# A change to a kernel

A Trainium2 kernel in raw Bass. Each change is traced through the code before it is run; then its result is given, and at the end why.

## The inputs

From the reference program:

~~~python
D_MODEL = 1024
BATCH = 1
SEQ = 512
DEPTH = 1
CHUNK = 64
Q_BLOCK = 64
ROPE_THETA = 500000.0
EPS = 1e-6
A_HEADS = 8
A_HEAD_DIM = 64
A_WIDTH = A_HEADS * A_HEAD_DIM
IDX_HEADS = 16
IDX_DIM = 64
TOPK_MAX = 256
B_HEADS = 4
B_HEAD_DIM = 128
B_WIDTH = B_HEADS * B_HEAD_DIM
CONV_WIDTH = 4
IN_SIZES = (
    A_WIDTH, A_WIDTH, A_WIDTH, A_WIDTH,
    IDX_HEADS * IDX_DIM, IDX_DIM, IDX_HEADS,
    B_WIDTH, B_WIDTH, B_WIDTH, B_WIDTH, B_WIDTH,
    B_HEADS, B_HEADS,
    D_MODEL, D_MODEL,
)
N_IN = sum(IN_SIZES)
kernel_name = 'hybrid_dsa_mlstm_gated_merge'
_drawn_inputs = setup_inputs
def setup_inputs(seed: int = 0) -> dict:
    key = jax.random.key(seed)
    ks = jax.random.split(key, 12)
    f32 = jnp.float32
    x = jax.random.normal(ks[0], (BATCH, SEQ, D_MODEL), f32)
    norm_g = 1.0 + 0.05 * jax.random.normal(ks[1], (DEPTH, D_MODEL), f32)
    w_in = jax.random.normal(ks[2], (DEPTH, D_MODEL, N_IN), f32) * D_MODEL ** -0.5
    conv_w = jax.random.normal(ks[3], (DEPTH, CONV_WIDTH, 2 * B_WIDTH), f32) * CONV_WIDTH ** -0.5
    conv_b = 0.02 * jax.random.normal(ks[4], (DEPTH, 2 * B_WIDTH), f32)
    b_igate = 0.1 * jax.random.normal(ks[5], (DEPTH, B_HEADS), f32)
    b_fgate = 3.0 + 3.0 * jax.random.uniform(ks[6], (DEPTH, B_HEADS), f32)
    head_norm_g = 1.0 + 0.05 * jax.random.normal(ks[7], (DEPTH, B_WIDTH), f32)
    w_branch_a = jax.random.normal(ks[8], (DEPTH, A_WIDTH, D_MODEL), f32) * A_WIDTH ** -0.5
    w_branch_b = jax.random.normal(ks[9], (DEPTH, B_WIDTH, D_MODEL), f32) * B_WIDTH ** -0.5
    w_out = jax.random.normal(ks[10], (DEPTH, D_MODEL, D_MODEL), f32) * D_MODEL ** -0.5
    final_norm_g = 1.0 + 0.05 * jax.random.normal(ks[11], (D_MODEL,), f32)
    return {'x': x, 'norm_g': norm_g, 'w_in': w_in, 'conv_w': conv_w, 'conv_b': conv_b,
            'b_igate': b_igate, 'b_fgate': b_fgate, 'head_norm_g': head_norm_g,
            'w_branch_a': w_branch_a, 'w_branch_b': w_branch_b, 'w_out': w_out,
            'final_norm_g': final_norm_g}
def setup_inputs(seed=0):
    import zlib
    import numpy as np
    out = dict(_drawn_inputs(seed))
    spreads = {}
    factors = {'conv_b': 8.0, 'b_igate': 8.0, 'head_norm_g': 3.752}
    for name, (base, spread) in spreads.items():
        noise = np.random.default_rng([zlib.crc32(name.encode()), seed]).standard_normal(out[name].shape)
        drawn = base * np.exp(spread * noise) if base else spread * noise
        out[name] = __import__('jax').numpy.asarray(drawn.astype(out[name].dtype))
    for name, factor in factors.items():
        out[name] = (out[name] * factor).astype(out[name].dtype)
    return out
~~~

## The kernel

This version passes the check below. Parts that the changes do not touch are left out, as marked.

~~~python
from contextlib import ExitStack
import concourse.bass as bass
from concourse import mybir
ALU = mybir.AluOpType
ACT = mybir.ActivationFunctionType
F32 = mybir.dt.float32
F32R = mybir.dt.float32r
I32 = mybir.dt.int32
P = 128
D_MODEL = 1024
SEQ = 512
CHUNK = 64
EPS = 1e-6
A_HEADS, A_DIM = 8, 64
IDX_HEADS, IDX_DIM = 16, 64
QUAD = 4
LINE = 256
B_HEADS, B_DIM = 4, 128
CONV_WIDTH = 4
# ... lines 20 to 25 stand in the diff
KT = D_MODEL // P
KW = WIDTH // P
SIZES = (("aq", 512), ("ak", 512), ("av", 512), ("az", 512), ("iq", 1024), ("ik", 64), ("iw", 16),
# ... lines 29 to 34 left out
    N_IN += _size
SMALL_A = IDX_DIM + IDX_HEADS
SMALL = SMALL_A + 2 * B_HEADS
# ... lines 38 to 47 stand in the diff
OUT0 = GATE0 + 3 * KT
N_SLOTS = OUT0 + KT
POOL_ROUNDS = (1, 2)
# ... lines 51 to 59 left out
SCORES = [(i, h) for i in (3, 2, 1) for h in range(IDX_HEADS)]
# ... lines 61 to 68 left out
def plan():
    at = {}
    def put(p, *job):
        at.setdefault(p, []).append(job)
# ... lines 73 to 83 stand in the diff
        p = first["av"] + 4 * h
        put(p - 2, "decay_b", h)
        put(p, "kt_b", h)
        put(p, "qk_b", h)
# ... lines 88 to 106 left out
OUT_UNITS = [(i, s, slice(s * WIDTH, (s + 1) * WIDTH)) for i in range(TILES) for s in range(2)][:-1] + \
    [(TILES - 1, 1, slice(WIDTH, WIDTH + WIDTH // 2)), (TILES - 1, 2, slice(WIDTH + WIDTH // 2, 2 * WIDTH))]
SHARE = 640
OA_LO_AT = {first_quarter("az") + 4 * j + 8: j for j in range(TILES - 2)}
LAST_SIDE = ("out_a_chan", TILES - 1)
# ... lines 112 to 118 stand in the diff
    bank, before, order = {}, {}, {}
    for job in [job for p in sorted(SIDE) for job in SIDE[p] if job[0] not in NOT_PE] + [LAST_SIDE]:
        order[job] = len(order)
# ... lines 122 to 136 left out
    at = {}
# ... lines 138 to 154 left out
def hybrid_kernel(nc, x, norm_g, w_in, conv_w, conv_b, b_igate, b_fgate, head_norm_g,
                  w_branch_a, w_branch_b, w_out, final_norm_g, ident_d, rope_d, out):
    ctx = ExitStack()
    with ctx:
        def sem(name):
            return ctx.enter_context(nc.semaphore(name))
# ... lines 161 to 165 left out
        def at(name, shape, dt, offset):
            return nc.alloc_sbuf_tensor_at(name, shape, dt, offset=offset)
# ... lines 168 to 171 left out
        z_norm_b = zone(2048)
        z_a = zone(18432)
        z_b = zone(6144)
        z_c = zone(16384)
        z_e = zone(8192)
        z_d = zone(8192)
        z_h = zone(12288)
# ... lines 179 to 181 left out
        z_g2 = zone(8256)
# ... lines 183 to 188 left out
        def const(name, shape, dt=F32):
            size = 4
            for n in shape[1:]:
                size *= n
            t = at(name, shape, dt, o[0])
            o[0] += (size + 31) // 32 * 32
            assert o[0] <= z_const + 3488
            return t
        ident = const("ident", [P, P])
        rope = const("rope", [P, TILES, 2, ROT])
        norm_col = const("norm_col", [P, KT])
        conv_w_col = const("conv_w_col", [P, 2 * B_HEADS, CONV_WIDTH])
        conv_b_col = const("conv_b_col", [P, 2 * B_HEADS])
        gate_bias = const("gate_bias", [P, 2 * B_HEADS])
        sumsq = const("sumsq", [P, TILES])
        rstd = const("rstd", [P, TILES])
# ... lines 205 to 211 stand in the diff
        m_end = const("m_end", [P, TILES - 1, B_HEADS])
        chunk_w = const("chunk_w", [P, 2 * TILES - 3, B_HEADS])
        en_m = const("en_m", [P, TILES, B_HEADS])
        top8 = const("top8", [P, TILES, 8])
# ... lines 216 to 227 left out
        neg_m = at("neg_m", [B_HEADS, SEQ], F32, z_negm)
# ... lines 229 to 232 left out
        sp = at("sp", [P, 2, SEQ], F32, z_a)
# ... lines 234 to 243 left out
        mask0 = score[:, 0, 2 * P:3 * P]
        x_tok = at("x_tok", [P, TILES, D_MODEL], F32, z_c)
        small_chan = at("small_chan", [SMALL, SEQ], F32, z_c)
# ... lines 247 to 254 stand in the diff
        m_lo = at("m_lo", [P, KT, SEQ], F32R, z_d)
        q_a = at("q_a", [P, TILES, KW, P], F32, z_e)
        q_twice = at("q_twice", [P, 2, 2, A_HEADS // 2, P], F32R, z_f)
# ... lines 258 to 284 left out
        pj = [ctx.enter_context(nc.psum_tensor(f"pj{b}", [P, WIDTH], F32)) for b in range(2)]
        tr = [ctx.enter_context(nc.psum_tensor(f"tr{b}", [P, WIDTH], F32)) for b in range(2)]
        qb = [ctx.enter_context(nc.psum_tensor(f"qb{b}", [P, WIDTH], F32)) for b in range(2)]
        ob = [ctx.enter_context(nc.psum_tensor(f"ob{b}", [P, WIDTH], F32)) for b in range(2)]
# ... lines 289 to 308 left out
        unit_full = sem("unit_full")
        unit_out = sem("unit_out")
# ... lines 311 to 316 left out
        rows_read = sem("rows_read")
# ... lines 318 to 321 left out
        neg_m_made = sem("neg_m_made")
        neg_m_kept = sem("neg_m_kept")
# ... lines 324 to 333 stand in the diff
        relu_made = sem("relu_made")
        relu_used = sem("relu_used")
# ... lines 336 to 406 left out
        def wait_lo(eng, n):
            if n in DVE_SLOTS:
                eng.wait_ge(lo_by_dve, DVE_SLOTS.index(n) + 1)
            else:
                eng.wait_ge(lo_by_pool, sum(1 for m in range(n + 1) if m not in DVE_SLOTS))
        def remainder(eng, n):
            if n in POOL_ROUNDS:
                eng.wait_ge(hi_by_pool, POOL_ROUNDS.index(n) + 1)
            else:
                eng.wait_ge(hi_made, sum(1 for m in range(n + 1) if m not in POOL_ROUNDS))
            m = slot_size(n)
            hi, lo = split_slot(n)
            eng.tensor_tensor(lo[:, 0:m], raw_slot(n)[:, 0:m], hi[:, 0:m].bitcast(F32), ALU.subtract).then_inc(lo_by_dve if n in DVE_SLOTS else lo_by_pool, 1)
        def slot_size(n):
            return KT * SMALL if n == 0 else SLOT
        def bank_of(job):
            return BANKS[RING_OF[job[0]]][BANK[job]]
        def wait_full(eng, job):
            eng.wait_ge(side_done, ORDER[job] + 1)
        def wait_read(eng, job):
            kind = job[0]
            if kind == "small_tok":
                eng.wait_ge(small_copied, 1)
# ... lines 430 to 443 stand in the diff
                eng.wait_ge(sp_made, job[1] + 1)
            elif kind == "kt_b":
                eng.wait_ge(k_tok_made, job[1] + 1)
            elif kind == "state_b":
                eng.wait_ge(state_made, job[1] + 1)
            elif kind == "pv_b":
                eng.wait_ge(cell_made, 2 * job[1] + job[2] + 1)
            elif kind == "qk_a":
                eng.wait_ge(z_made, job[1] + 1)
            elif kind == "probs_chan":
                eng.wait_ge(probs_t_made, job[1] + 1)
            elif kind == "pv_a":
                eng.wait_ge(o_at_made, ATTN[QUAD * job[1]][0] + 1)
            elif kind == "out_a_chan":
                eng.wait_ge(oa_gated, job[1] + 1)
            else:
                eng.wait_ge(o_lo, OUT_ORDER.index(job) + 1)
        def wait_unit_read(eng, u):
            if u >= len(UNITS) + 2 * KT:
                eng.wait_ge(y_added, u - len(UNITS) - 2 * KT + 1)
            elif u >= len(UNITS):
# ... lines 465 to 470 stand in the diff
                eng.wait_ge(bo_scaled, UNITS[u][1] + 1)
            elif UNITS[u][0] in ("bz", "az"):
                eng.wait_ge(zt_made, u - UNIT[("bz", 0)] + 1)
            else:
                eng.wait_ge(unit_out, u + 1)
        def wait_slot_used(eng, n):
            if n < N_SMALL_SLOTS:
                eng.wait_ge(unit_full, 1)
            elif n < GATE0:
                g, q = divmod(n - N_SMALL_SLOTS, 4)
                if q < 3:
                    eng.wait_ge(slot_used, 3 * g + q + 1)
                else:
                    eng.wait_ge(unit_full, max(u for u, v in enumerate(UNITS) if v[0] == GROUPS[g]) + 1)
            elif n < OUT0:
                c, q = divmod(n - GATE0, 3)
                if q < 2:
                    eng.wait_ge(unit_full, len(UNITS) + 2 * c + q + 1)
                else:
                    eng.wait_ge(branch_full, 2 * c + 2)
        def part(job, e):
# ... lines 492 to 505 stand in the diff
                return []
            n = group_slot(g) + 4
            if g in ("iq0", "iq1"):
# ... lines 509 to 517 left out
        def _(sp):
# ... lines 519 to 522 left out
            for j in range(TILES):
                sp.dma_start(x_tok[:, j, :], x_t[:, j, :]).then_inc(x_in[j], 16)
            def load(n):
                r = raw_place(n)
                if RAW <= n < LATE0:
                    wait_lo(sp, n - RAW)
# ... lines 529 to 540 left out
                elif n < OUT0:
                    c, q = divmod(n - GATE0, 3)
                    dst = raw.rearrange("p (k n) -> p k n", n=P)
                    if q < 2:
                        col = COL["ga" if q == 0 else "gb"] + c * P
                        sp.dma_start(dst, w_in_k[:, :, col:col + P]).then_inc(raw_in[r], 16)
                    else:
                        sp.dma_start(dst[:, 0:KW, :], wa_k[:, :, c * P:(c + 1) * P]).then_inc(raw_in[r], 16)
                        sp.dma_start(dst[:, KW:2 * KW, :], wb_k[:, :, c * P:(c + 1) * P]).then_inc(raw_in[r], 16)
                else:
                    k = n - OUT0
                    sp.dma_start(raw, w_out[k * P:(k + 1) * P, :]).then_inc(raw_in[r], 16)
            for n in range(LATE0):
                if n == OUT0:
                    wait_full(sp, LAST_SIDE)
# ... lines 556 to 558 left out
                if n == RAW - 1:
                    sp.dma_start(rope[:, :, :, :], rope_d.rearrange("(t p) a d -> p t a d", p=P)).then_inc(late_in, 16)
                    sp.dma_start(gate_bias[:, 0:B_HEADS], b_igate.partition_broadcast(P)).then_inc(late_in, 16)
                    sp.dma_start(gate_bias[:, B_HEADS:2 * B_HEADS], b_fgate.partition_broadcast(P)).then_inc(late_in, 16)
                    sp.dma_start(conv_b_col[:, :], conv_b).then_inc(late_in, 16)
                    sp.dma_start(conv_w_col[:, :, :], conv_w).then_inc(late_in, 16)
                if n == group_slot("ak"):
                    sp.wait_ge(neg_m_made, 1)
# ... lines 567 to 576 stand in the diff
            sp.wait_ge(branch_full, 2 * KT)
            sp.dma_start(final_row[:, :], final_norm_g.partition_broadcast(P)).then_inc(final_row_in, 16)
            out_t = out.rearrange("(t p) d -> p t d", p=P)
            for i in range(TILES):
                sp.wait_ge(y_scaled, i + 1)
                sp.dma_start(out_t[:, i, 0:SHARE], y_norm[:, i % 2, 0:SHARE]).then_inc(stored[i % 2], 16)
            for b in range(2):
                sp.wait_ge(stored[b], 32 * TILES // 2)
# ... lines 585 to 589 left out
        def _(pool):
# ... lines 591 to 595 left out
            pool.memset(one_col[:, :], 1.0)
            pool.memset(eps_col[:, 0:1], EPS)
            pool.memset(eps_col[:, 1:2], 4 * EPS).then_inc(eps_made, 1)
# ... lines 599 to 604 stand in the diff
                    pool.wait_ge(lo_by_pool, sum(1 for m in range(group_slot("bz") + 1) if m not in DVE_SLOTS))
                    for e in range(2):
                        other = slice((1 - e) * A_DIM, (2 - e) * A_DIM)
                        pool.memset(q_lo[other, :, e, :, :].bitcast(F32), 0.0).then_inc(q_lo_zeroed, 1)
                        pool.wait_ge(q_lo_zeroed, e + 1)
                if p in SPLIT_AT:
                    i = SPLIT_AT[p]
                    for e in range(2):
                        same = slice(e * A_DIM, (e + 1) * A_DIM)
                        pool.wait_ge(q_hi_made, 2 * i + e + 1)
                        hi = q_twice[same, i % 2, e, :, :]
                        pool.tensor_tensor(q_lo[same, i % 2, e, :, :], q_a[same, i, :, :],
# ... lines 617 to 622 stand in the diff
                        d = decay[:, h % 2, :].rearrange("p (c t) -> p c t", t=P)
                        pool.affine_select(out=d, in_=d, compare_op=ALU.is_ge, fill=0.0, base=0,
                                           pattern=[[0, TILES], [1, P]], channel_multiplier=-1).then_inc(decay_cut, 1)
# ... lines 626 to 631 left out
            def inverse_root():
                pool.wait_ge(b_var_made, TILES)
                mean, var = mean_var[:, :, :, 0], mean_var[:, :, :, 1]
                r, half, t = b_rstd[:, :, :], b_mean_neg[:, :, :], root_t[:, :, :]
# ... lines 636 to 645 left out
                pool.tensor_tensor(half, t, r, ALU.mult).then_inc(b_shift, 1)
            def gated_cell(j):
# ... lines 648 to 650 left out
                pool.tensor_tensor(ring, ring, cell[:, j, :, 0:B_DIM], ALU.mult).then_inc(gated_b_made, 1)
# ... lines 652 to 685 left out
        def _(act):
            steps = [0]
            def link(ins):
                steps[0] += 1
                ins.then_inc(act_step, 1)
                act.wait_ge(act_step, steps[0])
# ... lines 692 to 702 left out
            def round_slot(n):
# ... lines 704 to 709 left out
                act.activation(split_slot(n)[0][:, 0:m], raw_slot(n)[:, 0:m], ACT.Copy).then_inc(hi_made, 1)
# ... lines 711 to 718 left out
            def job_side(job):
                kind = job[0]
                if kind == "ik_chan":
                    wait_full(act, job)
                    act.activation(ik_hi[:, :], bank_of(job)[:, :], ACT.Copy).then_inc(ik_hi_made, 1)
                elif kind == "small_tok":
                    act.wait_ge(gate_in, 1)
                    link(act.activation(gate_t[:, :, :], gate_t[:, :, :], ACT.Exp, scale=-1.0))
                    act.activation(gate_t[:, :, :], gate_t[:, :, :], ACT.Ln, bias=one_col[:, 0:1])\
                        .then_inc(gate_ln, 1)
# ... lines 729 to 743 stand in the diff
                        act.activation(hi, src, ACT.Copy).then_inc(part_hi_made, 1)
                elif kind == "score":
                    s = job[1]
                    i, h = SCORES[s]
                    w = (i + 1) * P
                    wait_full(act, job)
                    if s >= RELUS:
                        act.wait_ge(relu_used, s - RELUS + 1)
# ... lines 752 to 773 left out
                elif kind == "kt_b":
# ... lines 775 to 780 left out
                    for c in range(TILES - 1):
                        ins = act.activation(k_tok[:, h % 2, c, :], bank_of(job)[:, c * P:(c + 1) * P], ACT.Copy,
                                             scale=chunk_w[:, c, h:h + 1])
                    ins.then_inc(k_tok_made, 1)
# ... lines 785 to 790 stand in the diff
                elif kind == "qk_a":
                    s = job[1]
# ... lines 793 to 797 left out
                elif kind in ("out_a_chan", "out_b_chan"):
                    j = job[1]
                    if kind == "out_a_chan":
                        act.wait_ge(oa_gated, j + 1)
                        act.activation(oa_hi[:, :, j * P:(j + 1) * P], o_at[:, j, :, :], ACT.Copy).then_inc(o_hi, 1)
# ... lines 803 to 807 left out
            def evacuate(u):
                g, j = UNITS[u]
                src = pj[u % 2]
                done = unit_out
# ... lines 812 to 818 stand in the diff
                        wait_full(act, old)
                    act.activation(stage[:, n % 2, :], src[:, :], ACT.Copy).then_inc(done, 1)
                elif g in CHAN_GROUPS:
                    b = j + (0 if g == "bq" else B_HEADS)
                    if b == 0:
                        wait_full(act, ("stage_chan", len(STAGED) - 1))
# ... lines 825 to 827 left out
                    act.activation(conv_acc[:, b % 2, :], src[:, :], ACT.Identity,
                                   scale=conv_w_col[:, b, CONV_WIDTH - 1:CONV_WIDTH],
                                   bias=conv_b_col[:, b:b + 1]).then_inc(done, 1)
                elif g == "bv":
# ... lines 832 to 837 stand in the diff
                    if n >= 2 + TILES:
                        act.wait_ge(zt_made, n - 1 - TILES)
                    dst = src if g == "bo" else gate_ring[n % 2]
                    act.activation(dst[:, :], src[:, :], ACT.Tanh, scale=0.5).then_inc(gate_t_made, 1)
            def split_queries(i):
                if i == 0:
# ... lines 844 to 850 stand in the diff
                        .then_inc(q_hi_made, 1)
                for e in range(2):
                    same, other = slice(e * A_DIM, (e + 1) * A_DIM), slice((1 - e) * A_DIM, (2 - e) * A_DIM)
                    act.activation(q_twice[other, i % 2, e, :, :], q_a[same, i, :, :], ACT.Copy)\
# ... lines 855 to 907 left out
            for m, (i, piece, cols) in enumerate(OUT_UNITS):
# ... lines 909 to 914 left out
                if cols.stop == D_MODEL:
# ... lines 916 to 921 left out
                    half = y_norm[:, i % 2, SHARE:D_MODEL]
# ... lines 923 to 927 left out
        def _(dve):
            steps = [0]
            def link(ins):
                steps[0] += 1
                ins.then_inc(dve_step, 1)
                dve.wait_ge(dve_step, steps[0])
# ... lines 934 to 953 left out
            def rotate(dst, src, tmp, cos, sin):
                link(dve.tensor_tensor(tmp[..., 0:HALF], src[..., HALF:ROT], sin[..., 0:HALF], ALU.mult))
                link(dve.tensor_tensor(tmp[..., HALF:ROT], src[..., 0:HALF], sin[..., HALF:ROT], ALU.mult))
                link(dve.tensor_tensor(dst[..., 0:ROT], src[..., 0:ROT], cos, ALU.mult))
# ... lines 958 to 963 stand in the diff
                                bank_of(job)[:, 0:TILES * SMALL].rearrange("p (t n) -> p t n", n=SMALL))\
                    .then_inc(small_copied, 1)
                dve.wait_ge(small_copied, 1)
                link(dve.tensor_tensor(gate_x[:, :, :], small_tok[:, :, SMALL_A:SMALL],
                                       gate_bias[:, :].unsqueeze(1).to_broadcast([P, TILES, 2 * B_HEADS]), ALU.add))
                absolute(gate_t[:, :, :], gate_x[:, :, B_HEADS:2 * B_HEADS]).then_inc(gate_in, 1)
                link(rotate(small_tok[:, :, 0:ROT], small_tok[:, :, 0:ROT], small_t[:, :, :],
                            rope[:, :, 0, :], rope[:, :, 1, :]))
                link(dve.tensor_copy(ik_twice[:, :, 0:IDX_DIM], small_tok[:, :, 0:IDX_DIM]))
# ... lines 973 to 1000 stand in the diff
                i, h = SCORES[s]
                w = (i + 1) * P
# ... lines 1003 to 1007 left out
                else:
                    dve.wait_ge(relu_used, s)
                    ins = dve.scalar_tensor_tensor(out=acc, in0=ob[s % RELUS][:, 0:w], scalar=wt, in1=acc,
                                                   op0=ALU.mult, op1=ALU.add)
                ins.then_inc(relu_used, 1)
                if h == IDX_HEADS - 1:
                    dve.wait_ge(relu_used, s + 1)
# ... lines 1015 to 1022 left out
            def conv(b):
                u = UNIT[("bq", 0)] + b
                dve.wait_ge(unit_out, u + 1)
                for t in range(CONV_WIDTH - 1):
                    late = CONV_WIDTH - 1 - t
                    acc = conv_acc[:, b % 2, late:SEQ]
                    ins = dve.scalar_tensor_tensor(
# ... lines 1030 to 1034 left out
            def job_side(job):
                kind = job[0]
                if kind == "small_tok":
                    small(job)
                elif kind == "gate_rows":
# ... lines 1040 to 1055 stand in the diff
                elif kind == "qk_b":
                    h = job[1]
                    wait_full(dve, job)
# ... lines 1059 to 1061 left out
                    dve.scalar_tensor_tensor(out=sp[:, h % 2, :], in0=bank_of(job)[:, :], scalar=float(B_DIM) ** -0.5,
                                             in1=decay[:, h % 2, :], op0=ALU.mult, op1=ALU.mult).then_inc(sp_made, 1)
                    dve.wait_ge(e_row_made, h + 1)
                    dve.scalar_tensor_tensor(out=q_e[:, h % 2, :], in0=qk_b[:, h, P:SEQ], scalar=float(B_DIM) ** -0.5,
                                             in1=e_row[:, h % 2, :], op0=ALU.mult, op1=ALU.mult).then_inc(q_e_made, 1)
# ... lines 1067 to 1074 left out
                elif kind == "state_b":
# ... lines 1076 to 1082 left out
                    for c in range(1, TILES - 1):
                        ins = dve.scalar_tensor_tensor(out=state[:, h % 2, c, :], in0=state[:, h % 2, c - 1, :],
# ... lines 1085 to 1116 left out
                elif kind in ("out_a_chan", "out_b_chan"):
                    j = job[1]
                    src = bank_of(job)[:, :].rearrange("p (b t) -> p b t", t=P)
                    if kind == "out_a_chan":
                        dve.wait_ge(o_at_made, j + 1)
                        wait_full(dve, job)
                        dve.scalar_tensor_tensor(out=o_at[:, j, :, :], in0=src, scalar=0.5, in1=o_at[:, j, :, :],
                                                 op0=ALU.mult, op1=ALU.mult).then_inc(oa_gated, 1)
                    else:
                        dve.wait_ge(o_hi, OUT_ORDER.index(job) + 1)
# ... lines 1127 to 1130 left out
            def oa_remainder(j):
                dve.wait_ge(oa_gated, j + 1)
                dve.wait_ge(o_hi, TILES + j + 1)
                dve.tensor_tensor(oa_lo[:, :, j * P:(j + 1) * P], o_at[:, j, :, :],
                                  oa_hi[:, :, j * P:(j + 1) * P].bitcast(F32), ALU.subtract).then_inc(o_lo, 1)
            def cell_scale():
                wait_read(dve, ("pv_b", B_HEADS - 1, 1))
                dve.wait_ge(en_made, 1)
                link(absolute(den[:, :, :], cell[:, :, :, B_DIM]))
                link(dve.tensor_tensor(den[:, :, :], den[:, :, :], en_m[:, :, :], ALU.max))
# ... lines 1141 to 1147 stand in the diff
                    src = pj[u % 2][:, :].rearrange("p (h d) -> p h d", d=A_DIM)
                    cos = rope[:, j, 0, :].unsqueeze(1).to_broadcast([P, A_HEADS, ROT])
                    sin = rope[:, j, 1, :].unsqueeze(1).to_broadcast([P, A_HEADS, ROT])
                    rotate_from_bank(st, src, cos, sin).then_inc(rotated, 1)
# ... lines 1152 to 1155 left out
                elif g == "bo":
# ... lines 1157 to 1164 left out
                    dve.tensor_tensor(c, gate, c, ALU.mult).then_inc(bo_scaled, 1)
                elif g in ("bz", "az"):
# ... lines 1167 to 1172 left out
                    ins = dve.scalar_tensor_tensor(out=ring, in0=gate_ring[n % 2][:, :], scalar=1.0,
# ... lines 1174 to 1206 left out
            for c in range(KT):
# ... lines 1208 to 1214 left out
                for s in range(2):
# ... lines 1216 to 1223 left out
                    bank = (qb if s == 0 else ob)[c % 2]
# ... lines 1225 to 1232 left out
            for m, (i, piece, cols) in enumerate(OUT_UNITS):
# ... lines 1234 to 1248 left out
                ins = dve.tensor_tensor(y_norm[:, i % 2, cols], y_tok[:, i % 2, cols], final_row[:, cols], ALU.mult)
# ... lines 1250 to 1258 left out
        def _(pe):
# ... lines 1260 to 1264 left out
            def w_part(n, a, b):
                hi, lo = split_slot(n)
# ... lines 1267 to 1279 left out
            def side(job):
# ... lines 1281 to 1283 left out
                bank = bank_of(job)
                if BEFORE[job] is not None:
                    wait_read(pe, BEFORE[job])
                if kind == "small_tok":
                    wait_unit_read(pe, 0)
                    for j in range(TILES):
                        ins = pe.transpose(bank[:, j * SMALL:(j + 1) * SMALL], small_chan[:, j * P:(j + 1) * P],
                                           ident[0:SMALL, 0:SMALL])
                elif kind == "ik_chan":
                    pe.wait_ge(ik_ready, 1)
                    for j in range(TILES):
# ... lines 1295 to 1310 stand in the diff
                    for b in range(4):
                        ins = pe.transpose(bank[:, b * P:(b + 1) * P], stage[:, n % 2, b * P:(b + 1) * P], ident[:, :])
                elif kind == "score":
# ... lines 1314 to 1318 left out
                    if s in (0, 8, 24, 40):
                        wait_read(pe, ("stage_chan", STAGED.index(("iq0" if h < 8 else "iq1", i))))
# ... lines 1321 to 1335 left out
                elif kind == "state_b":
                    h = job[1]
                    wait_read(pe, ("kt_b", h))
                    if h == 0:
                        pe.wait_ge(v_ones_made, 1)
                        pe.wait_ge(relu_used, len(SCORES))
# ... lines 1342 to 1344 left out
                elif kind == "pv_b":
# ... lines 1346 to 1349 left out
                    for c in (2 * g, 2 * g + 1):
                        cols = slice((c % 2) * (B_DIM + 1), (c % 2 + 1) * (B_DIM + 1))
                        ins = pe.matmul(bank[:, cols], sp[:, h % 2, c * P:(c + 1) * P], v_b[:, c, h, :],
                                        start=True, stop=(c == 0))
                        if c:
                            ins = pe.matmul(bank[:, cols], q_e[:, h % 2, (c - 1) * P:c * P], state[:, h % 2, c - 1, :],
                                            start=False, stop=True)
                elif kind == "qk_a":
                    s = job[1]
# ... lines 1359 to 1365 stand in the diff
                        pe.wait_ge(q_lo_made, 2 * (i + 1))
                    e, b = h % 2, h // 2
                    pe.matmul(bank[:, 0:w], q_twice[:, i % 2, e, b, :], k_parts[:, e, b, 0:w], start=True, stop=False)
# ... lines 1369 to 1374 left out
                elif kind == "pv_a":
# ... lines 1376 to 1378 left out
                    for d in range(0, QUAD, 2):
                        b = (h + d) // 2
                        for j in range(i + 1):
                            for e in range(2):
                                same = slice(e * A_DIM, (e + 1) * A_DIM)
# ... lines 1384 to 1393 left out
            for u, (g, j) in enumerate(UNITS):
                bank = pj[u % 2]
                if u >= 2:
                    wait_unit_read(pe, u - 2)
                if g == "small":
# ... lines 1399 to 1403 left out
                    ins.then_inc(unit_full, 1)
                    continue
                units = [v for v in UNITS if v[0] == g]
                for q in range(4):
                    n = group_slot(g) + q
                    if (g, j) == units[0]:
# ... lines 1410 to 1416 stand in the diff
                        ins = three(bank[:, :], a, b, k == 0, k == KT - 1)
                    if q == 3:
                        ins.then_inc(unit_full, 1)
# ... lines 1420 to 1423 left out
            for c in range(KT):
                for s in range(2):
# ... lines 1426 to 1431 left out
                    ins.then_inc(unit_full, 1)
# ... lines 1433 to 1438 left out
                for s, (hi, lo) in enumerate(((ob_hi, ob_lo), (oa_hi, oa_lo))[::-1]):
                    if c >= 2:
                        pe.wait_ge(sig_used, 2 * (c - 2) + s + 1)
                    bank = (qb if s == 0 else ob)[c % 2]
# ... lines 1443 to 1446 left out
            def out_part(m, ks):
                i, piece, cols = OUT_UNITS[m]
# ... lines 1449 to 1451 left out
                bank = pj[out_bank(m)][:, 0:cols.stop - cols.start]
# ... lines 1453 to 1482 left out
        args.append(nc.dram_tensor(name, a.shape, mybir.dt.from_np(a.dtype), kind="ExternalInput").ap())
# ... lines 1484 to 1498 left out
~~~

## The check

Each version is built for the chip and then run in the instruction-level simulator with its race detector on. The run must end, and the outputs must be finite and agree with the reference within bounds. A version can fail by a data race, a semaphore race, a deadlock, NaN or inf, wrong values, a read of memory that it has not written, or a refusal by the build. The simulator fills memory that was never written with NaN and refuses most reads of bytes that still belong to an earlier tile.

## Change 1, to the kernel above

~~~diff
--- before.py
+++ after.py
@@ -20,6 +20,7 @@
 TOPK = min(256, SEQ // 4)
 ROPE_THETA = 500000.0
 ROT = A_DIM // 4
+ROWS = 64
 HALF = ROT // 2
 WIDTH = 512
 TILES = SEQ // P
@@ -38,10 +39,12 @@
 GROUPS = ("iq0", "iq1", "aq", "ak", "bq", "bk", "bv", "av", "bo", "bz", "az")
 GROUP_COL = {"iq0": COL["iq"], "iq1": COL["iq"] + WIDTH, **{n: COL[n] for n in GROUPS[2:]}}
 CHAN_GROUPS = ("bq", "bk")
+TURNED = ("aq", "ak")
 UNITS = [("small", 0)] + [(g, j) for g in GROUPS for j in ((3, 2, 1) if g in ("iq0", "iq1") else range(TILES))]
 UNIT = {u: n for n, u in enumerate(UNITS)}
 N_IQ = 6
-STAGED = [u for u in UNITS if u[0] in ("iq0", "iq1", "aq", "ak")]
+STAGED = [u for u in UNITS if u[0] in ("iq0", "iq1")]
+TURNS = [(g, b) for g in TURNED for b in range(KW)]
 SLOT = 1024
 N_SMALL_SLOTS = 1
 GATE0 = N_SMALL_SLOTS + 4 * len(GROUPS)
@@ -73,11 +76,18 @@
     first = {g: first_quarter(g) for g in GROUPS}
     put(first["iq0"], "small_tok")
     put(first["iq0"] + 3, "ik_chan")
-    put(first["iq0"] + 8, "gate_rows", 1)
-    put(first["iq0"] + 8, "gate_rows", 0)
+    put(first["iq0"] + 8, "gate_rows")
     put(first["iq1"] + 3, "gate_cols")
     for n, u in enumerate(STAGED):
         put(4 * UNIT[u] + 4 + 2, "stage_chan", n)
+    for k in range(4):
+        put(first["ak"] + k, "swap", k)
+        put(first["ak"] + 8 + 3 * 7 + k, "swap", KW + k)
+    for m in range(len(TURNS)):
+        p = first["ak"] + 6 + 7 * m
+        put(p, "turn", m)
+        if TURNS[m][0] == "ak":
+            put(p + 3, "parts", m - KW)
     for s in range(len(SCORES)):
         put(score_place(s), "score", s)
     for h in range(B_HEADS):
@@ -112,7 +122,7 @@
 RING_OF = {"small_tok": "tr", "ik_chan": "tr", "gate_rows": "tr", "gate_cols": "tr", "stage_chan": "tr",
            "probs_chan": "tr", "out_a_chan": "tr", "out_b_chan": "tr",
            "score": "q", "qk_b": "q", "qk_a": "q", "pv_b": "o", "pv_a": "o", "kt_b": "tr", "state_b": "o"}
-NOT_PE = ("scales_in", "scales", "decay_b")
+NOT_PE = ("scales_in", "scales", "decay_b", "swap", "turn", "parts")
 def fills():
     n = {"tr": 0, "q": 0, "o": 0}
     last = {}
@@ -205,7 +215,6 @@
         idx_w = const("idx_w", [P, TILES, IDX_HEADS])
         gate_x = const("gate_x", [P, TILES, 2 * B_HEADS])
         gate_t = const("gate_t", [P, TILES, B_HEADS])
-        gate_l = const("gate_l", [P, TILES, 2 * B_HEADS])
         one_col = const("one_col", [P, 1])
         eps_col = const("eps_col", [P, 2])
         gate_tok = const("gate_tok", [P, 2, TILES, B_HEADS])
@@ -247,8 +256,15 @@
         small_tok = at("small_tok", [P, TILES, SMALL], F32, z_c + 2048)
         ik_twice = at("ik_twice", [P, TILES, P], F32, z_c + 4096)
         f_row = at("f_row", [B_HEADS, SEQ], F32, z_c + 6144)
-        a_row = at("a_row", [B_HEADS, SEQ], F32, z_c + 8192)
-        nm_row = at("nm_row", [B_HEADS, SEQ], F32, z_c + 10240)
+        max_row = at("max_row", [B_HEADS, SEQ], F32, z_c + 8192)
+        two_rows = at("two_rows", [ROWS, SEQ], F32, z_h + 10240)
+        a_row, nm_row = two_rows[0:B_HEADS, :], two_rows[32:32 + B_HEADS, :]
+        gate_l = at("gate_l", [P, TILES, P], F32, z_norm_b)
+        cos_t = at("cos_t", [P, SEQ], F32, z_a + 14336)
+        sin_t = at("sin_t", [P, SEQ], F32, z_a + 16384)
+        swapped = at("swapped", [P, KW, SEQ], F32, z_d)
+        raw_chan = [at("q_raw", [P, KW, SEQ], F32, z_g2), at("k_raw", [P, KW, SEQ], F32, z_a)]
+        k_chan = at("k_chan", [P, KW, SEQ], F32, z_g2)
         small_t = at("small_t", [P, TILES, ROT], F32, z_c + 12288)
         k_parts = at("k_parts", [P, 2, A_HEADS // 2, SEQ], F32R, z_c)
         m_hi = at("m_hi", [P, KT, SEQ], F32R, z_c)
@@ -324,10 +340,17 @@
         neg_m_spread = sem("neg_m_spread")
         gate_tok_made = sem("gate_tok_made")
         en_made = sem("en_made")
+        blank_made = sem("blank_made")
+        rope_made = sem("rope_made")
+        swap_in = sem("swap_in")
+        sin_made = sem("sin_made")
+        cos_made = sem("cos_made")
+        turned = sem("turned")
+        k_hi_made = sem("k_hi_made")
+        k_lo_made = sem("k_lo_made")
         rotated = sem("rotated")
         part_hi_made = sem("part_hi_made")
         part_lo_made = sem("part_lo_made")
-        q_a_turned = sem("q_a_turned")
         q_hi_made = sem("q_hi_made")
         q_lo_made = sem("q_lo_made")
         q_doubled = sem("q_doubled")
@@ -430,14 +453,12 @@
             elif kind == "ik_chan":
                 eng.wait_ge(ik_lo_made, 1)
             elif kind == "gate_rows":
-                eng.wait_ge(rows_read, 2 - job[1])
+                eng.wait_ge(rows_read, 2)
+                eng.wait_ge(rope_made, 4)
             elif kind == "gate_cols":
                 eng.wait_ge(gate_tok_made, 1)
             elif kind == "stage_chan":
-                if STAGED[job[1]][0] == "aq":
-                    eng.wait_ge(q_a_turned, job[1] - N_IQ + 1)
-                else:
-                    eng.wait_ge(part_lo_made, 2 * part_unit(job) + 2)
+                eng.wait_ge(part_lo_made, 2 * job[1] + 2)
             elif kind == "score":
                 eng.wait_ge(relu_made, job[1] + 1)
             elif kind == "qk_b":
@@ -465,6 +486,8 @@
                 eng.wait_ge(sig_made, u - len(UNITS) + 1)
             elif UNITS[u] in STAGED:
                 eng.wait_ge(rotated, STAGED.index(UNITS[u]) + 1)
+            elif UNITS[u] in TURNS:
+                eng.wait_ge(cos_made, TURNS.index(UNITS[u]) + 1)
             elif UNITS[u][0] in CHAN_GROUPS:
                 eng.wait_ge(conv_done, u - UNIT[("bq", 0)] + 1)
             elif UNITS[u][0] == "bo":
@@ -492,14 +515,14 @@
             g, j = STAGED[job[1]]
             same, other = slice(e * A_DIM, (e + 1) * A_DIM), slice((1 - e) * A_DIM, (2 - e) * A_DIM)
             src = bank_of(job)[same, :].rearrange("p (b t) -> p b t", t=P)
-            if g == "ak":
-                cols = slice(j * P, (j + 1) * P)
-                return src, k_parts[same, e, :, cols], k_parts[other, e, :, cols]
             b0 = 0 if g == "iq0" else 4
             cols = slice((j - 1) * P, j * P)
             return src, iq_parts[same, e, b0:b0 + 4, cols], iq_parts[other, e, b0:b0 + 4, cols]
-        def part_unit(job):
-            return job[1] if job[1] < N_IQ else job[1] - TILES
+        def k_part(b, e):
+            same, other = slice(e * A_DIM, (e + 1) * A_DIM), slice((1 - e) * A_DIM, (2 - e) * A_DIM)
+            return k_chan[same, b, :], k_parts[same, e, b, :], k_parts[other, e, b, :]
+        def turned_rows(g, b):
+            return (q_a[:, :, b, :] if g == "aq" else k_chan[:, b, :].rearrange("p (t n) -> p t n", n=P))
         def unit_slots(u):
             g, j = UNITS[u]
             if g == "small":
@@ -567,10 +590,11 @@
                     sp.dma_start(neg_m_d, neg_m[:, :]).then_inc(neg_m_kept, 16)
                 if n == group_slot("ak") + 1:
                     sp.wait_ge(neg_m_kept, 16)
+                    wait_full(sp, ("gate_cols",))
                     for h in range(B_HEADS):
                         sp.dma_start(neg_m_all[:, h, :], neg_m_d[h].partition_broadcast(P)).then_inc(neg_m_spread, 16)
                 if n == group_slot("bo"):
-                    sp.wait_ge(relu_used, len(SCORES))
+                    wait_full(sp, ("gate_rows",))
                     sp.dma_start(norm_b_row[:, :], head_norm_g.partition_broadcast(P)).then_inc(norm_row_in, 16)
             wait_slot_used(sp, OUT0 - 2)
             sp.dma_start(x_again[:, :, :], x_t).then_inc(x_again_in, 16)
@@ -599,6 +623,11 @@
             pool.memset(mask0, 0.0).then_inc(pool_step, 1)
             pool.wait_ge(pool_step, 1)
             pool.memset(mask0[0:CHUNK, CHUNK:P], MASKED).then_inc(pool_step, 1)
+            pool.memset(gate_l[:, :, :], 0.0)
+            pool.memset(two_rows[:, :], 0.0)
+            pool.memset(cos_t[:, :], 1.0)
+            pool.memset(sin_t[:, :], 0.0)
+            pool.memset(swapped[:, :, :], 0.0).then_inc(blank_made, 1)
             def side(p):
                 if p == first_quarter("bo"):
                     wait_full(pool, ("pv_b", B_HEADS - 1, 1))
@@ -617,6 +646,16 @@
                                            hi.bitcast(F32), ALU.subtract).then_inc(q_lo_made, 1)
                         pool.wait_ge(q_lo_made, 2 * i + e + 1)
                 for job in SIDE.get(p, []):
+                    if job[0] == "turn":
+                        m = job[1]
+                        g, b = TURNS[m]
+                        pool.wait_ge(rope_made, 4)
+                        pool.wait_ge(swap_in, 64 * (TURNED.index(g) + 1))
+                        pool.tensor_tensor(swapped[:, b, :], swapped[:, b, :], sin_t[:, :], ALU.mult).then_inc(sin_made, 1)
+                        pool.wait_ge(sin_made, m + 1)
+                        pool.wait_ge(cos_made, m + 1)
+                        part = swapped[:, b, :].rearrange("p (t n) -> p t n", n=P)
+                        pool.tensor_tensor(turned_rows(g, b), turned_rows(g, b), part, ALU.add).then_inc(turned, 1)
                     if job[0] == "decay_b":
                         h = job[1]
                         pool.wait_ge(decay_made, h + 1)
@@ -729,15 +768,30 @@
                 elif kind == "gate_cols":
                     act.wait_ge(gate_tok_made, 1)
                     act.activation(en_m[:, :, :], gate_tok[:, 1, :, :], ACT.Exp).then_inc(en_made, 1)
-                elif kind == "stage_chan" and STAGED[job[1]][0] == "aq":
-                    j = STAGED[job[1]][1]
+                elif kind == "gate_rows":
+                    act.wait_ge(blank_made, 1)
                     wait_full(act, job)
-                    act.activation(q_a[:, j, :, :],
-                                   bank_of(job)[:, :].rearrange("p (b t) -> p b t", t=P), ACT.Copy)\
-                        .then_inc(q_a_turned, 1)
+                    for first, dst in ((64, cos_t), (96, sin_t)):
+                        for rows in (slice(0, ROT), slice(A_DIM, A_DIM + ROT)):
+                            act.activation(dst[rows, :], bank_of(job)[first:first + ROT, :], ACT.Copy)\
+                                .then_inc(rope_made, 1)
+                elif kind == "swap":
+                    n, k = divmod(job[1], 4)
+                    act.wait_ge(unit_out, UNIT[(TURNED[n], KW - 1)] + 1)
+                    if n:
+                        act.wait_ge(turned, KW * n)
+                    e, half = divmod(k, 2)
+                    to, src = A_DIM * e + HALF * half, A_DIM * e + HALF * (1 - half)
+                    act.dma_start(swapped[to:to + HALF, :, :], raw_chan[n][src:src + HALF, :, :]).then_inc(swap_in, 16)
+                elif kind == "parts":
+                    b = job[1]
+                    if b == 0:
+                        act.wait_ge(gate_tok_made, 1)
+                    act.wait_ge(turned, KW + b + 1)
+                    for e in range(2):
+                        src, hi, _ = k_part(b, e)
+                        act.activation(hi, src, ACT.Copy).then_inc(k_hi_made, 1)
                 elif kind == "stage_chan":
-                    if STAGED[job[1]] == ("ak", 0):
-                        act.wait_ge(gate_tok_made, 1)
                     wait_full(act, job)
                     for e in range(2):
                         src, hi, _ = part(job, e)
@@ -785,6 +839,8 @@
                 elif kind == "pv_b":
                     h, g = job[1:]
                     wait_full(act, job)
+                    if (h, g) == (0, 0):
+                        act.wait_ge(k_lo_made, 2 * KW)
                     act.activation(cell[:, 2 * g:2 * g + 2, h, :],
                                    bank_of(job)[:, 0:2 * (B_DIM + 1)].rearrange("p (c d) -> p c d", d=B_DIM + 1),
                                    ACT.Copy).then_inc(cell_made, 1)
@@ -812,7 +868,9 @@
                 act.wait_ge(unit_full, u + 1)
                 if g == "small":
                     act.activation(small_chan[:, :], src[0:SMALL, :], ACT.Copy).then_inc(done, 1)
-                elif g in ("iq0", "iq1", "aq", "ak"):
+                elif g in TURNED:
+                    act.activation(raw_chan[TURNED.index(g)][:, j, :], src[:, :], ACT.Copy).then_inc(done, 1)
+                elif g in ("iq0", "iq1"):
                     n = STAGED.index((g, j))
                     if n >= 2:
                         old = ("stage_chan", n - 2)
@@ -832,6 +890,8 @@
                     act.activation(v_b[:, j, :, 0:B_DIM], src[:, :].rearrange("p (h d) -> p h d", d=B_DIM), ACT.Copy)\
                         .then_inc(done, 1)
                 elif g == "av":
+                    if j == 0:
+                        act.wait_ge(turned, len(TURNS))
                     act.activation(v_a[:, j, :], src[:, :], ACT.Copy).then_inc(done, 1)
                 else:
                     n = 4 * ("bo", "bz", "az").index(g) + j
@@ -844,7 +904,7 @@
                     wait_full(act, ("pv_b", B_HEADS - 1, 1))
                 if i >= 2:
                     wait_full(act, ("qk_a", A_HEADS * (i - 1) - 1))
-                act.wait_ge(q_a_turned, i + 1)
+                act.wait_ge(turned, KW)
                 for e in range(2):
                     same = slice(e * A_DIM, (e + 1) * A_DIM)
                     act.activation(q_twice[same, i % 2, e, :, :], q_a[same, i, :, :], ACT.Copy)\
@@ -958,6 +1018,7 @@
                 return dve.tensor_tensor(dst[..., 0:ROT], dst[..., 0:ROT], tmp, ALU.add)
             def absolute(dst, src):
                 return dve.scalar_tensor_tensor(out=dst, in0=src, scalar=-1.0, in1=src, op0=ALU.mult, op1=ALU.max)
+            log_f = gate_l[:, :, 32:32 + B_HEADS]
             def small(job):
                 wait_full(dve, job)
                 dve.tensor_copy(small_tok[:, :, :],
@@ -973,28 +1034,26 @@
                 dve.tensor_copy(ik_twice[:, :, IDX_DIM:P], small_tok[:, :, 0:IDX_DIM]).then_inc(ik_ready, 1)
                 dve.tensor_scalar(idx_w[:, :, :], small_tok[:, :, IDX_DIM:SMALL_A], float(IDX_HEADS) ** -0.5,
                                   None, ALU.mult)
+                dve.wait_ge(blank_made, 1)
+                dve.tensor_copy(gate_l[:, :, 64:P].rearrange("p t (a d) -> p t a d", d=32)[:, :, :, 0:ROT], rope[:, :, :, :])
                 link(dve.tensor_copy(gate_l[:, :, 0:B_HEADS], gate_x[:, :, 0:B_HEADS]))
-                link(dve.tensor_scalar(gate_l[:, :, B_HEADS:], gate_x[:, :, B_HEADS:], 0.0, None, ALU.min))
+                link(dve.tensor_scalar(log_f, gate_x[:, :, B_HEADS:], 0.0, None, ALU.min))
             def forget_log():
                 dve.wait_ge(gate_ln, 1)
-                dve.tensor_tensor(gate_l[:, :, B_HEADS:], gate_l[:, :, B_HEADS:], gate_t[:, :, :], ALU.subtract)\
+                dve.tensor_tensor(log_f, log_f, gate_t[:, :, :], ALU.subtract)\
                     .then_inc(gate_logs, 1)
             def rows(job):
-                if job[1] == 1:
-                    return
-                li, lf = ("gate_rows", 0), ("gate_rows", 1)
-                wait_full(dve, li)
-                ones = one_col[0:B_HEADS, 0:1].to_broadcast([B_HEADS, SEQ])
-                dve.tensor_tensor_scan(f_row[:, :], ones, bank_of(lf)[0:B_HEADS, :], 0.0, ALU.mult, ALU.add)\
+                wait_full(dve, job)
+                ones = one_col[32:32 + B_HEADS, 0:1].to_broadcast([B_HEADS, SEQ])
+                dve.tensor_tensor_scan(f_row[:, :], ones, bank_of(job)[32:32 + B_HEADS, :], 0.0, ALU.mult, ALU.add)\
                     .then_inc(rows_read, 1)
                 dve.wait_ge(rows_read, 1)
-                dve.tensor_tensor(a_row[:, :], bank_of(li)[0:B_HEADS, :], f_row[:, :], ALU.subtract)\
+                dve.tensor_tensor(a_row, bank_of(job)[0:B_HEADS, :], f_row[:, :], ALU.subtract)\
                     .then_inc(rows_read, 1)
                 dve.wait_ge(rows_read, 2)
-                link(dve.tensor_tensor_scan(nm_row[:, :], a_row[:, :], a_row[:, :], 0.0, ALU.max, ALU.max))
-                dve.tensor_scalar(neg_m[:, :], nm_row[:, :], -1.0, None, ALU.mult).then_inc(neg_m_made, 1)
-                dve.wait_ge(neg_m_made, 1)
-                dve.scalar_tensor_tensor(out=nm_row[:, :], in0=nm_row[:, :], scalar=-1.0, in1=f_row[:, :],
+                link(dve.tensor_tensor_scan(max_row[:, :], a_row, a_row, 0.0, ALU.max, ALU.max))
+                dve.tensor_scalar(neg_m[:, :], max_row[:, :], -1.0, None, ALU.mult).then_inc(neg_m_made, 1)
+                dve.scalar_tensor_tensor(out=nm_row, in0=max_row[:, :], scalar=-1.0, in1=f_row[:, :],
                                          op0=ALU.mult, op1=ALU.subtract).then_inc(rows_ready, 1)
             def score_step(job):
                 s = job[1]
@@ -1040,16 +1099,22 @@
                     rows(job)
                 elif kind == "gate_cols":
                     wait_full(dve, job)
-                    dve.tensor_copy(gate_tok[:, :, :, :].rearrange("p a t h -> p (a t h)"),
-                                    bank_of(job)[:, 0:2 * TILES * B_HEADS]).then_inc(gate_tok_made, 1)
+                    src = bank_of(job)[:, 0:TILES * ROWS].rearrange("p (t a h) -> p a t h", a=2, h=32)
+                    dve.tensor_copy(gate_tok[:, :, :, :], src[:, :, :, 0:B_HEADS]).then_inc(gate_tok_made, 1)
                 elif kind == "ik_chan":
                     dve.wait_ge(ik_hi_made, 1)
                     dve.tensor_tensor(ik_lo[:, :], bank_of(job)[:, :], ik_hi[:, :].bitcast(F32), ALU.subtract)\
                         .then_inc(ik_lo_made, 1)
-                elif kind == "stage_chan" and STAGED[job[1]][0] != "aq":
+                elif kind == "parts":
+                    b = job[1]
+                    for e in range(2):
+                        src, hi, lo = k_part(b, e)
+                        dve.wait_ge(k_hi_made, 2 * b + e + 1)
+                        dve.tensor_tensor(lo, src, hi.bitcast(F32), ALU.subtract).then_inc(k_lo_made, 1)
+                elif kind == "stage_chan":
                     for e in range(2):
                         src, hi, lo = part(job, e)
-                        dve.wait_ge(part_hi_made, 2 * part_unit(job) + e + 1)
+                        dve.wait_ge(part_hi_made, 2 * job[1] + e + 1)
                         dve.tensor_tensor(lo, src, hi.bitcast(F32), ALU.subtract).then_inc(part_lo_made, 1)
                 elif kind == "score":
                     score_step(job)
@@ -1141,7 +1206,15 @@
                 link(dve.reciprocal(den[:, :, :], den[:, :, :]))
             def unit(u):
                 g, j = UNITS[u]
-                if g in ("iq0", "iq1", "aq", "ak"):
+                if g in TURNED:
+                    if g == "ak" and j == 0:
+                        dve.wait_ge(swap_in, 64)
+                    if (g, j) == ("aq", 0):
+                        dve.wait_ge(rope_made, 4)
+                    dve.wait_ge(unit_out, u + 1)
+                    dve.tensor_tensor(turned_rows(g, j), pj[u % 2][:, :].rearrange("p (t n) -> p t n", n=P),
+                                      cos_t[:, :].rearrange("p (t n) -> p t n", n=P), ALU.mult).then_inc(cos_made, 1)
+                elif g in ("iq0", "iq1"):
                     n = STAGED.index((g, j))
                     dve.wait_ge(unit_out, u + 1)
                     st = stage[:, n % 2, :].rearrange("p (h d) -> p h d", d=A_DIM)
@@ -1295,16 +1368,13 @@
                         ins = pe.transpose(bank[:, j * P:(j + 1) * P], ik_twice[:, j, :], ident[:, :])
                 elif kind == "gate_rows":
                     pe.wait_ge(gate_logs, 1)
-                    c = job[1] * B_HEADS
                     for j in range(TILES):
-                        ins = pe.transpose(bank[0:B_HEADS, j * P:(j + 1) * P], gate_l[:, j, c:c + B_HEADS], ident[:, :])
+                        ins = pe.transpose(bank[:, j * P:(j + 1) * P], gate_l[:, j, :], ident[:, :])
                 elif kind == "gate_cols":
                     pe.wait_ge(rows_ready, 1)
-                    for a, row in enumerate((a_row, nm_row)):
-                        for j in range(TILES):
-                            c = (a * TILES + j) * B_HEADS
-                            ins = pe.transpose(bank[:, c:c + B_HEADS], row[:, j * P:(j + 1) * P],
-                                               ident[0:B_HEADS, 0:B_HEADS])
+                    for j in range(TILES):
+                        ins = pe.transpose(bank[:, j * ROWS:(j + 1) * ROWS], two_rows[:, j * P:(j + 1) * P],
+                                           ident[0:ROWS, 0:ROWS])
                 elif kind == "stage_chan":
                     n = job[1]
                     pe.wait_ge(rotated, n + 1)
@@ -1359,7 +1429,7 @@
                     i, h = ATTN[s]
                     w = (i + 1) * P
                     if s == 0:
-                        wait_read(pe, ("stage_chan", len(STAGED) - 1))
+                        pe.wait_ge(k_lo_made, 2 * KW)
                         pe.wait_ge(q_lo_zeroed, 2)
                     if h == 0:
                         pe.wait_ge(q_doubled, 2 * (i + 1))
@@ -1410,7 +1480,7 @@
                         wait_lo(pe, n)
                     for k in (2 * q, 2 * q + 1):
                         c = (k % 2) * WIDTH
-                        if g in CHAN_GROUPS:
+                        if g in CHAN_GROUPS + TURNED:
                             a, b = w_part(n, c + j * P, c + (j + 1) * P), h_part(k, 0, SEQ)
                         else:
                             a, b = h_part(k, j * P, (j + 1) * P), w_part(n, c, c + WIDTH)
~~~

### Trace

1. Hunks, in order.
- Constants: `ROWS = 64`, `TURNED`, `TURNS` (8 entries). `STAGED` shrinks to the 6 iq units.
- `plan`: one `gate_rows` job; new jobs `swap` 0-7, `turn` 0-7, `parts` 0-3. All three new kinds join `NOT_PE`.
- Tiles: `gate_l` becomes [128,4,128] at `z_norm_b`. `max_row` and `two_rows` are new; `a_row`/`nm_row` are rows 0-3 and 32-35 of `two_rows`. `cos_t`, `sin_t`, `swapped`, `q_raw`, `k_raw`, `k_chan` are new.
- Eight semaphores are added and `q_a_turned` is removed.
- Waits change in `wait_read`, `wait_unit_read`, and the SP loads of `neg_m_all` and `norm_b_row`.
- Pool: five memsets and the turn work. ACT: rope copies, swap DMAs, parts, raw evacuation. DVE: packed gates, cosine product, low parts. PE: packed transposes; aq and ak are produced channel-major.

2. Packed gate transpose. `gate_l` columns 0-3 hold the input gate, 32-35 `log_f`, 64-79 cosine, 96-111 sine. `[..., 64:P]` split by d=32 gives [128,4,2,32]; taking 16 columns matches `rope` [128,4,2,16]. The rest is zero from the Pool memset, and DVE executes `dve.wait_ge(blank_made, 1)` before its first write. PE waits `gate_logs`, raised by the last DVE write. Each transpose fills 128x128, so all 512 columns of the bank are written.

3. Two engines read that bank. Does this collide? DVE reads partitions 32-35 and 0-3; ACT reads 64-79 and 96-111. These are quadrants 1 and 0 against 2 and 3. The Trainium skill's PSUM page says collisions are per bank and 32-partition quadrant, and different quadrants of one bank run clean. Reuse waits for both: `rows_read, 2` and `rope_made, 4`.

4. Gate row operands. The scan takes `one_col[32:36]` and `bank[32:36]`, both starting at quadrant 1, and writes `f_row` at partition 0. The subtraction has both inputs at 0. `max_row` is linked before its readers. The `nm_row` operation now reads `max_row`, not its own output, so dropping `dve.wait_ge(neg_m_made, 1)` removes no needed order. Its two SBUF inputs both start at 0 and its output starts at 32.

5. `gate_cols`: four [64,128] slices give bank columns 0-63, 64-127, 128-191 and 192-255. The `p (t a h) -> p a t h` view with a=2, h=32 picks a in h 0-3 for a=0 and nm for a=1, which matches `gate_tok` [128,2,4,4]. Rows 4-31 and 36-63 are the zeros of `two_rows`, so no unwritten byte is transposed. `wait_full(sp, ("gate_cols",))` keeps the `neg_m_all` load behind PE's read of `two_rows`.

6. Channel-major aq and ak. Stationary columns `c + j*P` and moving `h_part(k, 0, SEQ)` give [128 channels, 512 tokens]. ACT copies to `raw_chan`, then raises `unit_out`; DVE waits for it before reading the same `pj` bank, so the two do not meet there. PE reuses the bank after `cos_made` index+1, which also implies that copy. `TURNS` order aq 0-3, ak 0-3 equals the order of `UNITS`.

7. Rotation arithmetic. For e=0, k=0 copies raw rows 8-15 to swapped 0-7 and k=1 copies 0-7 to 8-15; k=2,3 do the same at 64. This matches the old `rotate`, whose first half used `src[HALF:ROT]` with `sin[0:HALF]`. Rows 16-63 and 80-127 have cosine 1, sine 0 and swapped 0, so those channels pass unchanged. `q_a[:, :, b, :]` has the old [tile, block, token] layout.

8. Swap counts. Four DMAs add 64. Could a second-set increment satisfy the wait for 64? Second-set jobs wait `turned, 4`; each of those turns follows `swap_in, 64`, so the first set is complete before the second starts. The second target is 128, every increment included. ACT passed `blank_made` in its earlier `gate_rows` job, so no swap meets the memset of `swapped`.

9. Deadlock check, as places relative to `first["ak"]`: swaps at 0-3; aq turns at 6, 13, 20, 27; second swaps at 29-32; ak turns at 34, 41, 48, 55; parts at 37, 44, 51, 58; av starts at 64. Each wait points to an earlier place or, one way only, to the same place, as DVE's parts wait for ACT's. DVE's ak 0 needs swaps 0-3; those need aq 3's evacuation. The ACT line placing `evacuate` against side jobs is left out, but swap 0 sits in the following unit's first quarter. No cycle is visible.

10. `z_g2`: `k_chan` overwrites `q_raw`. DVE's first ak write waits `swap_in, 64`, after all reads of `q_raw`. A cell tile of 4*4*129*4 = 8256 bytes would fill this zone; its declaration is omitted. ACT waits `k_lo_made, 8` before writing `cell`. The last low parts follow their high parts, so both readers of `k_chan` are finished.

11. `z_a`: `k_raw` takes bytes 0-8191 and `sp` 0-4095. DVE writes `sp` at place 64 or later, after its parts at 58. That part waited `k_hi_made, 8`, which ACT reaches only after `turned, 8`, which needs `swap_in, 128`. The DMA reads have therefore landed. `turned, 8` also covers the reads of `cos_t` (bytes 14336-16383) and `sin_t` (16384-18431). ACT waits `turned, 8` before `v_a`, protecting `swapped` if they share bytes.

12. `k_parts` still overlays `z_c`. Part 0 waits `gate_tok_made`, past the readers of `max_row` and `f_row`. Inputs of the low-part subtraction both start at 0 or both at 64. High goes to the same half and low to the other, as before. PE waits `k_lo_made, 8` before attention.

13. `q_a`: Pool adds in place after `cos_made` and `sin_made`; ACT's split waits `turned, 4`. Pool's two inputs start at partition 0.

14. `norm_b_row` no longer waits for all scores. `gate_l`'s last read is PE's `gate_rows`, closed by `wait_full(sp, ("gate_rows",))`. Whether another tile shares `z_norm_b`, or whether `z_d`, `z_h` and `z_g2` have early users, stands in omitted declarations and is left undecided.

15. Weighing: the printed lines show no unordered access, bad shape, miscounted semaphore or cycle. The riskiest new access is reuse of `k_raw` and `k_chan` storage, closed by `turned, 8` through `k_hi_made` and by `act.wait_ge(k_lo_made, 2 * KW)`. A race over an unseen alias is the leading alternative. The forecast is a pass.

Verdict before the run: it passes the check (chance of passing: 71 in 100).

### Result

The version passed the check. It also gave the right result on a Trainium2 chip.

## Why change 1 passed

A near version failed with a data race:

~~~text
PsumBankConflict: PSUM bank conflict (core 0): DVE READ(pj0) and the earlier Activation READ(pj0) both use PSUM bank 0, partitions 0-31, and nothing orders them: the earlier instruction is Activation instruction #125 and engine DVE is only synchronized with Activation instructions through #123.
Prior Instruction I-966 : ACT Activation wait:S[unit_full]>=15 out=[dt.float32@k_raw_112_set+1536:[[2048, 128], [1, 512]]] in=[dt.float32@pj0_set:[[512, 128], [1, 512]], 0, 1, 0] func=ActivationFunctionType.Copy  update:S[unit_out]++1
[cut]
~~~

From that version to this one:

~~~diff
--- before.py
+++ after.py
@@ -81,7 +81,7 @@
     for n, u in enumerate(STAGED):
         put(4 * UNIT[u] + 4 + 2, "stage_chan", n)
-    for n, g in enumerate(TURNED):
-        for k in range(4):
-            put(first[g] + 16 + k, "swap", 4 * n + k)
+    for k in range(4):
+        put(first["ak"] + k, "swap", k)
+        put(first["ak"] + 8 + 3 * 7 + k, "swap", KW + k)
     for m in range(len(TURNS)):
         p = first["ak"] + 6 + 7 * m
@@ -488,5 +488,4 @@
                 eng.wait_ge(rotated, STAGED.index(UNITS[u]) + 1)
             elif UNITS[u] in TURNS:
-                eng.wait_ge(unit_out, u + 1)
                 eng.wait_ge(cos_made, TURNS.index(UNITS[u]) + 1)
             elif UNITS[u][0] in CHAN_GROUPS:
@@ -1213,5 +1212,5 @@
                     if (g, j) == ("aq", 0):
                         dve.wait_ge(rope_made, 4)
-                    dve.wait_ge(unit_full, u + 1)
+                    dve.wait_ge(unit_out, u + 1)
                     dve.tensor_tensor(turned_rows(g, j), pj[u % 2][:, :].rearrange("p (t n) -> p t n", n=P),
                                       cos_t[:, :].rearrange("p (t n) -> p t n", n=P), ALU.mult).then_inc(cos_made, 1)
~~~

The easiest break is the bank `pj[u % 2]` of each `aq` and `ak` unit, read by two engines. ACT copies it to `raw_chan`; DVE multiplies it by `cos_t`. Both cover all partitions, so reads alone collide. In this version DVE executes `dve.wait_ge(unit_out, u + 1)`, and ACT's copy raises `unit_out` on completion. PE then reuses the bank after `cos_made`, which implies the copy, so PE needs no wait of its own on `unit_out`.

The near version had `dve.wait_ge(unit_full, u + 1)`. That count releases ACT and DVE together. Its message names the pair: DVE READ(pj0) against the Activation READ(pj0) that writes `k_raw` at +1536 and waits `unit_full` >= 15, which is u = 14, `("ak", 3)`. DVE was synchronized only through Activation #123, and the copy is #125. The `unit_out` wait in `wait_unit_read` held back PE, not DVE.

The deciding rule is the skill's PSUM page and agrees with the message: two engines on one bank and 32-partition quadrant collide, ScalarE and VectorE reads included. The page reports wrong data and status 1004 on trn2; the near version on a chip is not run. The passing version gave the right result on the chip.

The trace in hindsight. The forecast was right. Step 6 decided it: DVE waits `unit_out` before reading the bank that ACT copies, and `cos_made` carries that order to PE. Step 15 called storage reuse riskiest, while the near version broke at step 6's bank. Steps 5 (where `neg_m_all` lies), 9 (placing of `evacuate`), 10 (the `cell` declaration) and 14 rested partly on left-out lines. The pass settles, for the simulator's run, the doubts of steps 9 and 14 about a cycle and an unseen alias.

To carry over. When a change gives a PSUM bank a second reader on another engine in the same 32-partition quadrant, check that the second reader waits for the first reader's completion, not only for the matmul, and that the bank's next writer waits for the last of the chain.
